# A change to a kernel

A Trainium2 kernel in Tile for eight cores. Each change is traced through the code before it is run; then its result is given, and at the end why.

## The inputs

From the reference program:

~~~python
D_MODEL = 1024
BATCH = 1
SEQ = 256
DEPTH = 2
MIX_WIDTH = D_MODEL
GMLP_WIDTH = MIX_WIDTH // 2
N_GMLP_HEADS = 8
GMLP_HEAD_DIM = GMLP_WIDTH // N_GMLP_HEADS
CHUNK = 128
DIFF_WIDTH = MIX_WIDTH - GMLP_WIDTH
N_DIFF_HEADS = 4
DIFF_V_DIM = DIFF_WIDTH // N_DIFF_HEADS
DIFF_HEAD_DIM = DIFF_V_DIM // 2
BLOCK_Q = 128
IN_WIDTH = 2 * GMLP_WIDTH + 3 * DIFF_WIDTH
D_FF = ((8 * D_MODEL // 3 + 127) // 128) * 128
N_EXPERTS = 8
TOP_K = 2
D_FF_EXPERT = D_FF
N_DENSE = (DEPTH + 1) // 2
N_MOE = DEPTH // 2
N_MOD = 6
EPS = 1e-6
kernel_name = "hybrid_gmlp_diffattn_moe_adaln"
_drawn_inputs = setup_float32
def setup_float32(seed: int = 0) -> dict:
    key = jax.random.key(0)
    ks = jax.random.split(key, 32)
    f32 = jnp.float32
    nrm = lambda k, shape, s: jax.random.normal(k, shape, f32) * s
    D = D_MODEL
    return {
        "x": nrm(ks[0], (BATCH, SEQ, D), 1.0),
        "c": nrm(ks[1], (BATCH, D), 1.0),
        "w_ada": nrm(ks[2], (DEPTH, D, N_MOD * D), 0.5 * D ** -0.5),
        "b_ada": nrm(ks[3], (DEPTH, N_MOD * D), 0.02),
        "norm1_g": 1.0 + nrm(ks[4], (DEPTH, D), 0.02),
        "norm2_g": 1.0 + nrm(ks[5], (DEPTH, D), 0.02),
        "w_in": nrm(ks[6], (DEPTH, D, IN_WIDTH), D ** -0.5),
        "w_out": nrm(ks[7], (DEPTH, MIX_WIDTH, D), MIX_WIDTH ** -0.5),
        "gmlp_vnorm_g": 1.0 + nrm(ks[8], (DEPTH, GMLP_WIDTH), 0.02),
        "gmlp_ws": nrm(ks[9], (DEPTH, N_GMLP_HEADS, CHUNK, CHUNK), CHUNK ** -0.5),
        "gmlp_bs": 1.0 + nrm(ks[10], (DEPTH, N_GMLP_HEADS, CHUNK), 0.1),
        "lam_q1": nrm(ks[11], (DEPTH, DIFF_HEAD_DIM), 0.1),
        "lam_k1": nrm(ks[12], (DEPTH, DIFF_HEAD_DIM), 0.1),
        "lam_q2": nrm(ks[13], (DEPTH, DIFF_HEAD_DIM), 0.1),
        "lam_k2": nrm(ks[14], (DEPTH, DIFF_HEAD_DIM), 0.1),
        "diff_subln_g": 1.0 + nrm(ks[15], (DEPTH, DIFF_V_DIM), 0.02),
        "ffn_w_gate": nrm(ks[16], (N_DENSE, D, D_FF), D ** -0.5),
        "ffn_w_up": nrm(ks[17], (N_DENSE, D, D_FF), D ** -0.5),
        "ffn_w_down": nrm(ks[18], (N_DENSE, D_FF, D), D_FF ** -0.5),
        "w_router": nrm(ks[19], (N_MOE, D, N_EXPERTS), D ** -0.5),
        "moe_w_gate": nrm(ks[20], (N_MOE, N_EXPERTS, D, D_FF_EXPERT), D ** -0.5),
        "moe_w_up": nrm(ks[21], (N_MOE, N_EXPERTS, D, D_FF_EXPERT), D ** -0.5),
        "moe_w_down": nrm(ks[22], (N_MOE, N_EXPERTS, D_FF_EXPERT, D), D_FF_EXPERT ** -0.5),
        "final_g": 1.0 + nrm(ks[23], (D,), 0.02),
    }
def setup_float32(seed=0):
    import zlib
    import numpy as np
    out = dict(_drawn_inputs(seed))
    spreads = {}
    factors = {'norm1_g': 7.039,
     'norm2_g': 3.762,
     'gmlp_vnorm_g': 8.0,
     'lam_q1': 4.446,
     'lam_k1': 4.929,
     'lam_q2': 6.103,
     'lam_k2': 5.383,
     'diff_subln_g': 25.076,
     'final_g': 8.525}
    for name, (base, spread) in spreads.items():
        noise = np.random.default_rng([zlib.crc32(name.encode()), seed]).standard_normal(out[name].shape)
        drawn = base * np.exp(spread * noise) if base else spread * noise
        out[name] = __import__('jax').numpy.asarray(drawn.astype(out[name].dtype))
    for name, factor in factors.items():
        out[name] = (out[name] * factor).astype(out[name].dtype)
    return out
def setup_inputs():
    return {k: jnp.asarray(v).astype(jnp.bfloat16) for k, v in setup_float32(0).items()}
~~~

## The kernel

This version passes the check below. Parts that the changes do not touch are left out, as marked.

~~~python
import math
from concourse import bass, mybir
F32 = mybir.dt.float32
F16 = mybir.dt.float16
BF = mybir.dt.bfloat16
I32 = mybir.dt.int32
ACT = mybir.ActivationFunctionType
ALU = mybir.AluOpType
AX = mybir.AxisListType
ALLC = ("core_a", "core_b", "hbm")
G = [list(range(8))]
EPS = 1e-6
XS = 1.0 / 16.0
HS = 1.0 / 16.0
GC = 2.0 * 0.7978845608028654 * 0.044715
CAP = 96
NF = 22
# ... lines 18 to 21 left out
        "w_out": (None, None, ALLC),
        "gmlp_ws": (None, ALLC, None, None),
        "gmlp_bs": (None, ALLC, None),
        "gmlp_vnorm_g": (None, ALLC),
        "final_g": (ALLC,),
        "ffn_w_gate": (None, None, ALLC),
        "ffn_w_up": (None, None, ALLC),
        "ffn_w_down": (None, ALLC, None),
        "w_router": (None, ALLC, None),
        "moe_w_gate": (None, ALLC, None, None),
        "moe_w_up": (None, ALLC, None, None),
        "moe_w_down": (None, ALLC, None, None),
    }
# ... lines 35 to 46 stand in the diff
            return cc, cc.sems[i], cc.remote_dma_broadcast_einops(dst, src, remote_sem=cc.sems[i], repeat=pattern), dst
        def a2a(cc, i, dst, src, pattern="R p S f -> S p R f"):
            return cc, cc.sems[i], cc.remote_dma_broadcast_einops(dst, src, remote_sem=cc.sems[i], rearrange=pattern), dst
        def arrive(h):
            cc, sem, inc, dst = h
# ... lines 52 to 64 stand in the diff
        vecs = T([64, 128], BF, "vecs")
        S.dma_start(out=vecs[32:44, :], in_=ins["b_ada"][:, :].rearrange("l (k p) -> (l k) p", p=128))
        S.dma_start(out=vecs[0:16, :], in_=ins["norm1_g"][:, :].rearrange("l (k p) -> (l k) p", p=128))
        x_nat = T([128, 2, 1024], BF, "x_nat", "hid1")
        S.dma_start(out=x_nat[:], in_=ins["x"][0].rearrange("(t p) d -> p t d", p=128))
        S.dma_start(out=vecs[16:32, :], in_=ins["norm2_g"][:, :].rearrange("l (k p) -> (l k) p", p=128))
        S.dma_start(out=vecs[44:46, :], in_=ins["diff_subln_g"][:, :])
        S.dma_start(out=vecs[46:48, 0:64], in_=ins["gmlp_vnorm_g"][:, :])
        ws = T([128, 2, 128], BF, "ws")
        lamv = T([128, 4, 2, 64], BF, "lamv", "qT")
        bsB = T([64, 2, 128], BF, "bsB")
        wr = T([128, 8], BF, "wr")
        fgB = T([128, 128], BF, "fgB")
        wada = [None, None]
        win = [None, None]
        wo = [None, None]
        def load_ada(l):
            wada[l] = T([128, 8, 768], BF, f"wada{l}", "wada")
            src = ins["w_ada"][l].rearrange("(p j) f -> p j f", j=8)
            for h in range(2):
                sl = slice(384 * h, 384 * h + 384)
                bulk(wada[l][:, :, sl], src[:, :, sl])
        def load_in(l):
            win[l] = T([128, 8, 512], BF, f"win{l}", "win")
            wv = ins["w_in"][l].rearrange("(k p) f -> p k f", p=128)
            bulk(win[l][:, :, 384:512], wv[:, :, bass.ds((spid // 2) * 128 + 1536, 128)])
            bulk(win[l][:, :, 256:384], wv[:, :, bass.ds((spid // 2) * 128 + 1024, 128)])
            bulk(win[l][:, :, 64:128], wv[:, :, bass.ds(spid * 64 + 512, 64)])
            bulk(win[l][:, :, 128:256], wv[:, :, bass.ds((spid // 2) * 128 + 2048, 128)])
            bulk(win[l][:, :, 0:64], wv[:, :, bass.ds(spid * 64, 64)])
        def load_out(l):
            wo[l] = (T([64, 8, 128], BF, f"woa{l}", "woa"), T([128, 4, 128], BF, f"wob{l}", "wob"))
            bulk(wo[l][0][:], ins["w_out"][l, 0:512].rearrange("(h p) f -> p h f", p=64))
            bulk(wo[l][1][:], ins["w_out"][l, 512:1024].rearrange("(h p) f -> p h f", p=128))
        fgu = T([128, 2, 8, 352], BF, "fgu")
        fg, fu = fgu[:, 0], fgu[:, 1]
        fd = T([128, 3, 1024], BF, "fd")
        mg = T([128, 8, NF * 128], BF, "mg")
        mu = T([128, 8, NF * 128], BF, "mu")
        def load_gu(f):
            sl = slice(f * 256, f * 256 + 256)
            for dst, n in ((mg, "moe_w_gate"), (mu, "moe_w_up")):
                for k in (0, 4):
# ... lines 108 to 120 stand in the diff
        V.memset(eps_c[:], EPS)
        ident_f = T([128, 128], F32, "ident_f")
        GP.memset(ident_f[:], 0.0)
        GP.affine_select(out=ident_f[:], in_=ident_f[:], compare_op=ALU.not_equal, fill=1.0, base=0, pattern=[[-1, 128]], channel_multiplier=1)
        ident_b = T([128, 128], BF, "ident_b")
# ... lines 126 to 133 stand in the diff
        iota_i = T([128, 3 * CAP], I32, "iota_i", "sq")
        GP.iota(iota_i[:], pattern=[[1, 3 * CAP]], base=1, channel_multiplier=0)
        iota = T([128, 3 * CAP], F32, "iota")
        V.tensor_copy(iota[:], iota_i[:])
        band = T([128, 384], BF, "band", "eva")
        GP.memset(band[:], 0.0)
        GP.affine_select(out=band[:], in_=band[:], compare_op=ALU.is_ge, fill=-1e30, base=128, pattern=[[-1, 384]], channel_multiplier=1)
        vpid = V.partition_id()
        maskb = T([128, 256], BF, "maskb")
        V.tensor_copy(maskb[:], band[:, bass.ds((1 - vpid % 2) * 128, 256)])
        ones8 = T([64, 128], F32, "ones8")
        V.memset(ones8[:], 0.125)
        sel8 = T([64, 8], F32, "sel8")
        V.tensor_reduce(out=sel8[:], in_=ident_f[0:64, 0:64].rearrange("p (r e) -> p e r", e=8), axis=AX.X, op=ALU.add)
        GP.dma_start(out=ws[:], in_=ins["gmlp_ws"][:, 0].rearrange("l t s -> t l s"))
        for i, n in enumerate(("lam_q1", "lam_k1", "lam_q2", "lam_k2")):
            GP.dma_start(out=lamv[:, i], in_=ins[n][:, :].unsqueeze(0).broadcast_to([128, 2, 64]))
        GP.dma_start(out=bsB[:], in_=ins["gmlp_bs"][:, 0, :].unsqueeze(0).broadcast_to([64, 2, 128]))
        GP.dma_start(out=wr[:], in_=ins["w_router"][0])
        GP.dma_start(out=fgB[:], in_=ins["final_g"][:].unsqueeze(0).broadcast_to([128, 128]))
        ps = PS((128, 64), BF)
        PE.transpose(ps[:, 0:48], vecs[0:48, :], ident_b[0:48, 0:48])
        vT = T([128, 64], F32, "vT")
        V.tensor_scalar(out=vT[:, 0:32], in0=ps[:, 0:32], scalar1=XS, scalar2=None, op0=ALU.mult)
        V.tensor_copy(vT[:, 32:46], ps[:, 32:46])
        V.tensor_copy(vT[0:64, 46:48], ps[0:64, 46:48])
        lam_init = [0.8 - 0.6 * math.exp(-0.3 * l) for l in range(2)]
        def sigmoid_neg(out, in_, scale=1.0, bias=None):
            if bias is None:
                S.activation(out, in_, ACT.Exp, scale=scale)
# ... lines 164 to 194 stand in the diff
            g1 = T([128, 8], F32, f"gs1_{l}")
            V.scalar_tensor_tensor(out=g1[:], in0=mf[:, 8:16], scalar=1.0, in1=vT[:, 8 * l : 8 * l + 8], op0=ALU.add, op1=ALU.mult)
            g2 = T([128, 8], F32, f"gs2_{l}")
            V.scalar_tensor_tensor(out=g2[:], in0=mf[:, 32:40], scalar=1.0, in1=vT[:, 16 + 8 * l : 24 + 8 * l], op0=ALU.add, op1=ALU.mult)
            h1 = T([128, 8], F16, f"shh1_{l}")
            V.tensor_copy(h1[:], mf[:, 0:8])
            h2 = T([128, 8], F16, f"shh2_{l}")
            V.tensor_copy(h2[:], mf[:, 24:32])
            ow = T([128, 5], F32, f"own{l}")
            V.tensor_copy(ow[:, 0:1], mf[:, bass.ds(vpid + 16, 1)])
            V.tensor_copy(ow[:, 1:2], mf[:, bass.ds(vpid + 40, 1)])
            V.tensor_copy(ow[:, 2:3], g1[:, bass.ds(vpid, 1)])
            V.tensor_copy(ow[:, 3:4], g2[:, bass.ds(vpid, 1)])
# ... lines 208 to 214 stand in the diff
        V.memset(eps_x[:], EPS * XS * XS)
        NX = 1024.0 / (XS * XS)
        xT = T([128, 8, 256], BF, "xT", "recv")
        ssq0 = T([128, 2], F32, "ssq0")
        sqj = T([128, 1024], F32, "sqj", "part")
        for t in range(2):
            ps = PS((128, 8, 128), BF)
            for k in range(8):
# ... lines 223 to 229 stand in the diff
        rsB = T([128, 256], F32, "rsB")
        rs_of(rsP[:], ssq0[:], NX, eps_x)
        ps = PS((128, 256))
        for t in range(2):
            diag = T([128, 128], F32, "diag", bufs=2)
            V.tensor_scalar(out=diag[:], in0=ident_f[:], scalar1=rsP[:, t : t + 1], scalar2=None, op0=ALU.mult)
            PE.matmul(ps[:, t * 128 : (t + 1) * 128], ones_f[:], diag[:], start=True, stop=True)
        V.tensor_copy(rsB[:], ps[:])
        modulation_use(0)
        xh = T([128, 8, 256], F16, "xh")
        xl = T([128, 8, 256], F16, "xl")
        for k in range(8):
            if k % 2:
# ... lines 243 to 255 stand in the diff
        V.tensor_tensor(out=nlam[:], in0=le[:, 1], in1=le[:, 0], op=ALU.subtract)
        for l in range(2):
            V.tensor_scalar(out=nlam[:, l : l + 1], in0=nlam[:, l : l + 1], scalar1=-lam_init[l], scalar2=None, op0=ALU.add)
            V.tensor_scalar(out=vT[:, 44 + l : 45 + l], in0=vT[:, 44 + l : 45 + l], scalar1=1.0 - lam_init[l], scalar2=None, op0=ALU.mult)
        wsT = T([128, 2, 128], BF, "wsT")
        for l in range(2):
            ps = PS((128, 128), BF)
            PE.transpose(ps[:], ws[:, l, :], ident_b[:])
            V.tensor_copy(wsT[:, l, :], ps[:])
            GP.affine_select(out=wsT[:, l, :], in_=wsT[:, l, :], compare_op=ALU.is_ge, fill=0.0, base=0, pattern=[[1, 128]], channel_multiplier=-1)
        eva = T([64, 8, 256], F16, "eva")
# ... lines 267 to 279 stand in the diff
            bps = PS((128, 8))
            for n, (a, b) in enumerate(((256, 384), (0, 64))):
                for k in range(8):
                    PE.matmul(bps[0 : b - a, n : n + 1], W[:, k, a:b], shh1[l][:, k : k + 1], start=k == 0, stop=k == 7)
            bq[l] = T([128, 2], F32, f"bq{l}")
            V.tensor_scalar(out=bq[l][:, 0:1], in0=bps[:, 0:1], scalar1=0.125, scalar2=None, op0=ALU.mult)
            V.tensor_copy(bq[l][0:64, 1:2], bps[0:64, 1:2])
            shB = T([128, 8, 128], F16, "shB", "t1", 2)
            V.tensor_copy(shB[:], shh1[l][:].unsqueeze(2).broadcast_to([128, 8, 128]))
            bn = PS((128, 192))
            for k in range(8):
                PE.matmul(bn[:], shB[:, k, :], W[:, k, 64:256], start=k == 0, stop=k == 7)
            bnat[l] = T([128, 192], F32, f"bnat{l}", "bnat")
            V.tensor_copy(bnat[l][:], bn[:])
        def mixer(l, hook):
            W = win[l]
# ... lines 296 to 335 stand in the diff
            gss = T([128, 2], F32, "gss")
            for t in range(2):
                S.activation(gt[:, t, :], gg[:, t, :], ACT.Square, accum_out=gss[:, t : t + 1])
            rs_of(gss[:], gss[:], 64.0, eps_c)
# ... lines 340 to 352 stand in the diff
                va = T([64, 2, 128], F32, "va")
                V.scalar_tensor_tensor(
                    out=va[:], in0=vmp[0:64, :].rearrange("p (c t) -> p c t", c=2), scalar=vT[0:64, 46 + l : 47 + l],
                    in1=bsB[:, l, :].unsqueeze(1).broadcast_to([64, 2, 128]), op0=ALU.mult, op1=ALU.add)
# ... lines 357 to 393 stand in the diff
        st = T([8, 520], F32, "st")
        stg = T([64, 520], F32, "stg")
        GP.memset(st[:], 0.0)
        wrf = T([128, 8], F32, "wrf")
        GP.tensor_copy(wrf[:], wr[:])
        def stats(router=False):
            sq = T([128, 256], F32, "sq")
# ... lines 401 to 407 stand in the diff
                ps = PS((8, 260))
                PE.matmul(ps[:, 0:256], wrf[:], xf[:], start=True, stop=True)
                S.copy(st[:, 256:512], ps[:, 0:256])
# ... lines 411 to 417 stand in the diff
                PE.matmul(ps[:, t : t + 1], stg[:, t * 128 : (t + 1) * 128], ones8[:, 0:1], start=True, stop=True)
            rs_of(rsP[:], ps[:], NX, eps_x)
        def send_norm(scol, lo, extra=None):
            with group([xh[:], stg[:]] + ([xl[:]] if lo else []) + ([extra[0]] if extra else []), 3 if lo or extra else 2) as cc:
# ... lines 422 to 428 stand in the diff
                    hs.append(bcast(cc, 2, xl[:], lw[:]))
                hs.append(bcast(cc, 1, stg[:, 0:n], st[:, 0:n], "R e t -> S (R e) t"))
                if extra:
# ... lines 432 to 472 stand in the diff
            sg = T([128, 256], F32, "sg", bufs=2)
            sigmoid_neg(sg[0:n], t1[0:n, 0], -1.0)
            V.tensor_tensor(out=t1[0:n, 1], in0=ps[0:n, 1], in1=rs2[0:n], op=ALU.mult)
            V.scalar_tensor_tensor(out=t1[0:n, 1], in0=t1[0:n, 1], scalar=bg[0:n, ft, 1:2], in1=t1[0:n, 0], op0=ALU.add, op1=ALU.mult)
            V.tensor_tensor(out=hid0[0:n, ft, :], in0=t1[0:n, 1], in1=sg[0:n], op=ALU.mult)
        part = T([128, 2, 8, 128], F16, "part")
# ... lines 479 to 484 stand in the diff
                for b in range(0, 8, 4):
                    ps = PS((128, 4, 128))
                    for i in range(4):
                        for ft, (o, n) in enumerate(FT):
# ... lines 489 to 500 stand in the diff
                PE.matmul(ps[:, t * 128 : (t + 1) * 128], ident_h[:], recv[:, t, r, :], start=r == 0, stop=r == 7)
        V.scalar_tensor_tensor(out=x_own[:], in0=ps[:], scalar=g2s[:], in1=x_own[:], op0=ALU.mult, op1=ALU.add)
        md_spec = [(0, 4, "md0"), (4, 5, "fgu"), (9, 3, "fd"), (12, 6, "wada"), (18, 4, "win")]
        mds = [T([128, n, 1024], BF, f"md{a}", tg) for a, n, tg in md_spec]
        for (a, n, _), t in zip(md_spec, mds):
            for o in range(n):
                f = a + o
                bulk(t[:, o], ins["moe_w_down"][0, 0, f * 128 : (f + 1) * 128])
        def mdf(ft):
# ... lines 510 to 531 stand in the diff
        V.tensor_copy(sth[:], stg[:, 512:513].broadcast_to([64, 128]))
        ps = PS((128, 8))
        PE.matmul(ps[:], sth[:], sel8[:], start=True, stop=True)
        V.tensor_copy(lgb[:], ps[:])
        ps = PS((128, 2, 8))
        for t in range(2):
            PE.matmul(ps[:, t, :], stg[:, 256 + t * 128 : 256 + (t + 1) * 128], sel8[:], start=True, stop=True)
        lg = T([128, 2, 8], F32, "lg")
        m8 = T([128, 2, 8], F32, "m8")
        lo = T([128, 2, 2], F32, "lo")
        for t in range(2):
            V.scalar_tensor_tensor(out=lg[:, t, :], in0=ps[:, t, :], scalar=rsP[:, t : t + 1], in1=lgb[:], op0=ALU.mult, op1=ALU.add)
            V.max(out=m8[:, t, :], in_=lg[:, t, :])
        mask = T([128, 2], F32, "mask")
        V.tensor_tensor(out=mask[:], in0=lg[:, :, bass.ds(vpid, 1)].rearrange("p t o -> p (t o)"), in1=m8[:, :, 1], op=ALU.is_ge)
        maskh = T([128, 2], BF, "maskh")
        V.tensor_copy(maskh[:], mask[:])
        pos = PS((128, 4))
        PE.matmul(pos[:, 0:1], upper[:], maskh[:, 0:1], start=True, stop=True)
        PE.matmul(pos[:, 1:2], upper[:], maskh[:, 1:2], start=True, stop=False)
        PE.matmul(pos[:, 1:2], ones_b[:], maskh[:, 0:1], start=False, stop=True)
        PE.matmul(pos[:, 2:3], ones_b[:], maskh[:, 0:1], start=True, stop=False)
        PE.matmul(pos[:, 2:3], ones_b[:], maskh[:, 1:2], start=False, stop=True)
        posm = T([128, 2], F32, "posm")
        V.tensor_tensor(out=posm[:], in0=pos[:, 0:2], in1=mask[:], op=ALU.mult)
        cnt = T([1, 1], I32, "cnt")
        V.tensor_copy(cnt[:], pos[0:1, 2:3])
        V.tensor_tensor(out=lo[:, :, 0], in0=lg[:, :, bass.ds(vpid, 1)].rearrange("p t o -> p (t o)"), in1=m8[:, :, 0], op=ALU.subtract)
        V.tensor_tensor(out=lo[:, :, 1], in0=m8[:, :, 1], in1=m8[:, :, 0], op=ALU.subtract)
        S.activation(lo[:], lo[:], ACT.Exp)
        gate = T([128, 2], F32, "gate")
        V.tensor_scalar(out=gate[:], in0=lo[:, :, 1], scalar1=1.0, scalar2=None, op0=ALU.add)
        V.reciprocal(gate[:], gate[:])
        V.tensor_tensor(out=gate[:], in0=gate[:], in1=lo[:, :, 0], op=ALU.mult)
        shsel = shf2[1]
        def expert(p):
            slots = iota[:, p * CAP : (p + 1) * CAP]
            Pr = T([128, 2, CAP], F16, "Pr")
            Pg = T([128, 2, CAP], F16, "Pg")
            for t in range(2):
                V.tensor_scalar(out=Pr[:, t, :], in0=slots, scalar1=posm[:, t : t + 1], scalar2=rsP[:, t : t + 1], op0=ALU.is_equal, op1=ALU.mult)
            hs = T([128, 8, CAP], F16, "hs")
            for k0 in range(0, 8, 4):
                ps = PS((128, 4, CAP))
# ... lines 576 to 578 left out
                V.tensor_tensor(out=hs[:, k0 : k0 + 4, :], in0=ps[:], in1=shsel[:, k0 : k0 + 4].unsqueeze(2).broadcast_to([128, 4, CAP]), op=ALU.add)
            for t in range(2):
                V.tensor_scalar(out=Pg[:, t, :], in0=slots, scalar1=posm[:, t : t + 1], scalar2=gate[:, t : t + 1], op0=ALU.is_equal, op1=ALU.mult)
            PgT = T([CAP, 256], F16, "PgT")
            ps = PS((128, 256), F16)
            for t in range(2):
                PE.transpose(ps[0:CAP, t * 128 : (t + 1) * 128], Pg[:, t, :], ident_h[:])
            V.tensor_copy(PgT[:], ps[0:CAP, :])
            hid = T([128, NF, CAP], F16, "hid", "hid1")
            for f in range(0, NF, 2):
                ps = PS((128, 2, 2, CAP))
                for j in range(2):
                    for i, w in enumerate((mg, mu)):
# ... lines 592 to 596 left out
                sigmoid_neg(sg[:], gl[:], -1.0)
                V.scalar_tensor_tensor(out=gl[:], in0=ps[:, 1], scalar=HS, in1=gl[:], op0=ALU.mult, op1=ALU.mult)
                V.tensor_tensor(out=hid[:, f : f + 2, :], in0=gl[:], in1=sg[:], op=ALU.mult)
            od = [PS((128, 512)) for _ in range(2)]
            for ft in range(NF):
                for h in range(2):
                    PE.matmul(od[h][0:CAP, :], hid[:, ft, :], mdf(ft)[:, h * 512 : (h + 1) * 512], start=ft == 0, stop=ft == NF - 1)
            osel = T([CAP, 1024], F16, "osel")
            V.tensor_copy(osel[:, 0:512], od[0][0:CAP, :])
            S.copy(osel[:, 512:1024], od[1][0:CAP, :])
            for t in range(2):
                for b in range(0, 8, 4):
                    ps = PS((128, 4, 128))
                    for i in range(4):
                        PE.matmul(ps[:, i, :], osel[:, (b + i) * 128 : (b + i + 1) * 128], PgT[:, t * 128 : (t + 1) * 128], start=True, stop=True)
                    dst = part[:, t, b : b + 4, :]
                    if p:
                        V.tensor_tensor(out=dst, in0=ps[:], in1=dst, op=ALU.add)
                    else:
                        (V.tensor_copy if b == 0 else S.copy)(dst, ps[:])
        dg2 = T([128, 128], F16, "dg2")
        V.tensor_scalar(out=dg2[:], in0=ident_f[:], scalar1=own[1][:, 1:2], scalar2=1.0 / HS, op0=ALU.mult, op1=ALU.mult)
        fgS = T([128, 128], F32, "fgS", "oo")
        V.tensor_scalar(out=fgS[:], in0=fgB[:], scalar1=XS, scalar2=None, op0=ALU.mult)
# ... lines 621 to 625 left out
        with group([recv[:]], 2) as cc:
            hs = [a2a(cc, t, recv[:, t], part[:, t]) for t in range(2)]
# ... lines 628 to 630 left out
        yg = T([128, 2, 8, 65], F32, "yg", "eva")
        ynh = yn[:].bitcast(F16)
        ygh = yg[:].bitcast(F16)
        o_sb = T([128, 2, 8, 128], BF, "o_sb", "xh")
        with group([yg[:]], 2) as cc:
            hs = []
            for t in range(2):
                fx = PS((128, 128))
# ... lines 639 to 641 left out
                fj = T([128, 128], F32, "diag", bufs=2)
                S.activation(fj[:], fx[:], ACT.Square, accum_out=yn[:, t, 64:65])
                V.tensor_tensor(out=ynh[:, t, 0:128], in0=fx[:], in1=fgS[:], op=ALU.mult)
                hs.append(bcast(cc, t, yg[:, t], yn[:, t]))
# ... lines 646 to 648 left out
        for t in range(2):
            V.tensor_reduce(out=fs[:, t : t + 1], in_=yg[:, t, :, 64], axis=AX.X, op=ALU.add)
            rs_of(fs[:, t : t + 1], fs[:, t : t + 1], NX, eps_x)
            src = ygh[:, t, :, 0:128]
            if t == 0:
                V.tensor_scalar(out=o_sb[:, t], in0=src, scalar1=fs[:, t : t + 1], scalar2=None, op0=ALU.mult)
            else:
                V.tensor_scalar(out=o_sb[:, t, 0:5], in0=src[:, 0:5], scalar1=fs[:, t : t + 1], scalar2=None, op0=ALU.mult)
                S.activation(o_sb[:, t, 5:8], src[:, 5:8], ACT.Copy, scale=fs[:, t : t + 1])
            SY.dma_start(out=outs[0][0, t * 128 : (t + 1) * 128, :], in_=o_sb[:, t].rearrange("p r d -> p (r d)"))
~~~

## The check

Each version is built for the chip and then run in the instruction-level simulator with its race detector on. The run must end, and the outputs must be finite and agree with the reference within bounds. A version can fail by a data race, a semaphore race, a deadlock, NaN or inf, wrong values, a read of memory that it has not written, or a refusal by the build. The simulator fills memory that was never written with NaN and refuses most reads of bytes that still belong to an earlier tile. Tile gives a tile its slot at its first write; tiles of one tag take their slots in the order in which the code first writes them, while other ready work may be reordered; a deadlock over slots is found when the kernel is built.

## Change 1, to the kernel above

~~~diff
--- before.py
+++ after.py
@@ -35,12 +35,16 @@
 def kernel(tc, ins, outs):
     nc = tc.nc
     V, S, PE, GP, SY = nc.vector, nc.scalar, nc.tensor, nc.gpsimd, nc.sync
-    with tc.sbuf_pool(name="sb", bufs=1) as sb, tc.psum_pool(name="ps", bufs=8) as pp:
+    with tc.sbuf_pool(name="sb", bufs=1) as sb, tc.psum_pool(name="ps", bufs=7) as pp, tc.manual_schedule(engines={mybir.EngineType.PE}):
         S.preload_act_table_set("natural_log_exp_and_others")
         def T(shape, dt, name, tag=None, bufs=None):
             return sb.tile(shape, dt, name=name, tag=tag or name, bufs=bufs or 1)
         def PS(shape=(128, 512), dt=F32):
             return pp.tile(list(shape), dt, name="ps", tag="ps")
+        dum = pp.tile([128, 4, 128], F32, name="dum", tag="dum", bufs=1)
+        def warm(n):
+            for _ in range(n):
+                PE.matmul(dum[:], ones_b[:], ones_b[:].unsqueeze(1).broadcast_to([128, 4, 128]), start=True, stop=True)
         def group(dsts, n):
             return tc.collective(replica_groups=G, shared_outs=[d for d in dsts], sems=n)
         def bcast(cc, i, dst, src, pattern="R p f -> S p R f"):
@@ -52,13 +56,18 @@
             cc.wait_inc(sem, inc, acquire=[dst])
         def dep(a, b):
             tc.add_manual_dep(a.ins, b.ins.name, mybir.DependencyInfo(mybir.DependencyClass.Sync, mybir.DependencyReason.DATA), reason="order")
-        issued = []
-        def bulk(out, in_, back=3):
-            d = SY.dma_start(out=out, in_=in_)
-            if len(issued) >= back:
-                dep(d, issued[-back])
-            issued.append(d)
-            return d
+        issued, queue = [], []
+        def bulk(out, in_):
+            queue.append((out, in_))
+        def release(n=None, after=None, back=3):
+            for i in range(len(queue) if n is None else n):
+                out, in_ = queue.pop(0)
+                d = SY.dma_start(out=out, in_=in_)
+                if len(issued) >= back:
+                    dep(d, issued[-back])
+                if i == 0 and after is not None:
+                    dep(d, after)
+                issued.append(d)
         spid = SY.partition_id()
         c_sb = T([128, 8], BF, "c_sb")
         SY.dma_start(out=c_sb[:], in_=ins["c"][0, :].rearrange("(p j) -> p j", j=8))
@@ -108,13 +117,17 @@
                     bulk(dst[:, k : k + 4, sl], ins[n][0, 0].rearrange("(k p) f -> p k f", p=128)[:, k : k + 4, sl])
         load_ada(0)
         load_in(0)
+        release(4)
         load_out(0)
+        load_ada(1)
         for d, n in ((fg, "ffn_w_gate"), (fu, "ffn_w_up")):
             for k in (0, 4):
                 bulk(d[:, k : k + 4], ins[n][0].rearrange("(k p) f -> p k f", p=128)[:, k : k + 4])
         bulk(fd[:, 0:2], ins["ffn_w_down"][0, 0:256].rearrange("(k p) f -> p k f", p=128))
         bulk(fd[0:96, 2], ins["ffn_w_down"][0, 256:352])
-        load_ada(1)
+        ones_b = T([128, 128], BF, "ones_b")
+        V.memset(ones_b[:], 1.0)
+        warm(30)
         ones_f = T([128, 128], F32, "ones_f")
         V.memset(ones_f[:], 1.0)
         eps_c = T([128, 1], F32, "eps_c")
@@ -126,8 +139,6 @@
         V.tensor_copy(ident_b[:], ident_f[:])
         ident_h = T([128, 128], F16, "ident_h")
         V.tensor_copy(ident_h[:], ident_f[:])
-        ones_b = T([128, 128], BF, "ones_b")
-        V.memset(ones_b[:], 1.0)
         upper = T([128, 128], BF, "upper")
         GP.memset(upper[:], 1.0)
         GP.affine_select(out=upper[:], in_=upper[:], compare_op=ALU.is_ge, fill=0.0, base=0, pattern=[[1, 128]], channel_multiplier=-1)
@@ -164,31 +175,30 @@
             else:
                 S.activation(out, in_, ACT.Exp, scale=scale, bias=bias)
             S.activation(out, out, ACT.Ln, bias=1.0)
-            S.activation(out, out, ACT.Exp, scale=-1.0)
+            return S.activation(out, out, ACT.Exp, scale=-1.0)
         def rs_of(out, ssq, n, eps):
             p = out.shape[0]
             S.activation(out, ssq, ACT.Ln, scale=1.0 / n, bias=eps[0:p, :])
             S.activation(out, out, ACT.Exp, scale=-0.5)
         sc0 = T([128, 8], F32, "sc0")
         V.tensor_scalar(out=sc0[:], in0=c_sb[:], scalar1=-40.0, scalar2=None, op0=ALU.max)
-        sigmoid_neg(sc0[:], sc0[:], -1.0)
+        sc_last = sigmoid_neg(sc0[:], sc0[:], -1.0)
         scT = T([128, 8], F16, "scT")
         V.tensor_tensor(out=scT[:], in0=sc0[:], in1=c_sb[:], op=ALU.mult)
         gs1, gs2, shh1, shh2, own, shf2, mods_sb, m_sb = [], [], [], [], [], [], [], []
         def order(a, b):
             tc.add_manual_dep(a.ins, b.ins.name, mybir.DependencyInfo(mybir.DependencyClass.NoSync, mybir.DependencyReason.DATA), reason="order")
-        def modulation(l, last=None):
+        def modulation(l):
             ps = PS((128, 8))
             for i in range(6):
                 for j in range(8):
-                    mm = PE.matmul(ps[:, i : i + 1], wada[l][:, j, i * 128 : (i + 1) * 128], scT[:, j : j + 1], start=j == 0, stop=j == 7)
-                    if last is not None:
-                        order(mm, last)
+                    PE.matmul(ps[:, i : i + 1], wada[l][:, j, i * 128 : (i + 1) * 128], scT[:, j : j + 1], start=j == 0, stop=j == 7)
             m = T([128, 6], F32, f"m{l}")
-            V.tensor_tensor(out=m[:], in0=ps[:, 0:6], in1=vT[:, 32 + 6 * l : 38 + 6 * l], op=ALU.add)
+            op = V.tensor_tensor(out=m[:], in0=ps[:, 0:6], in1=vT[:, 32 + 6 * l : 38 + 6 * l], op=ALU.add)
             mods = T([128, 8, 6], F32, f"mods{l}")
             mods_sb.append(mods)
             m_sb.append(m)
+            return op
         def modulation_use(l):
             mods = mods_sb[l]
             mf = mods[:].rearrange("p r i -> p (r i)")
@@ -208,7 +218,8 @@
             V.tensor_copy(ow[:, 4:5], mf[:, bass.ds(vpid + 24, 1)])
             gs1.append(g1), gs2.append(g2), shh1.append(h1), shh2.append(h2), own.append(ow)
             shf2.append(mf[:, 24:32])
-        modulation(0)
+        m0 = modulation(0)
+        release(9, m0)
         with group([mods_sb[0][:]], 1) as cc:
             arrive(bcast(cc, 0, mods_sb[0][:], m_sb[0][:]))
         eps_x = T([128, 1], F32, "eps_x")
@@ -223,7 +234,8 @@
                 PE.transpose(ps[:, k, :], x_nat[:, t, k * 128 : (k + 1) * 128], ident_b[:])
             (V.tensor_copy if t == 0 else S.copy)(xT[:, :, t * 128 : (t + 1) * 128], ps[:])
         for t in range(2):
-            S.activation(sqj[:], x_nat[:, t, :], ACT.Square, accum_out=ssq0[:, t : t + 1])
+            sqi = S.activation(sqj[:], x_nat[:, t, :], ACT.Square, accum_out=ssq0[:, t : t + 1])
+            order(sqi, sc_last)
         x_own = T([128, 256], F32, "x_own")
         V.tensor_copy(x_own[:], xT[:, bass.ds(vpid, 1), :].rearrange("p o t -> p (o t)"))
         rsP = T([128, 2], F32, "rsP")
@@ -243,13 +255,15 @@
                 S.activation(xh[:, k, :], xT[:, k, :], ACT.Copy, scale=gs1[0][:, k : k + 1])
             else:
                 V.tensor_scalar(out=xh[:, k, :], in0=xT[:, k, :], scalar1=gs1[0][:, k : k + 1], scalar2=None, op0=ALU.mult)
+        warm(6)
         for k in range(8):
-            V.scalar_tensor_tensor(out=xl[:, k, :], in0=xT[:, k, :], scalar=gs1[0][:, k : k + 1], in1=xh[:, k, :], op0=ALU.mult, op1=ALU.subtract)
+            xli = V.scalar_tensor_tensor(out=xl[:, k, :], in0=xT[:, k, :], scalar=gs1[0][:, k : k + 1], in1=xh[:, k, :], op0=ALU.mult, op1=ALU.subtract)
         lp = T([128, 2, 2, 64], F32, "lp", "kT")
         GP.tensor_tensor(out=lp[:, 0], in0=lamv[:, 0], in1=lamv[:, 1], op=ALU.mult)
         GP.tensor_tensor(out=lp[:, 1], in0=lamv[:, 2], in1=lamv[:, 3], op=ALU.mult)
         ls = T([128, 2, 2], F32, "ls")
-        V.tensor_reduce(out=ls[:], in_=lp[:], axis=AX.X, op=ALU.add)
+        lsi = V.tensor_reduce(out=ls[:], in_=lp[:], axis=AX.X, op=ALU.add)
+        order(lsi, xli)
         le = T([128, 2, 2], F32, "le")
         S.activation(le[:], ls[:], ACT.Exp)
         nlam = T([128, 2], F32, "nlam")
@@ -267,13 +281,13 @@
         evb = T([128, 8, 128], F16, "evb")
         qm = T([128, 2, 128], F32, "qm")
         GP.memset(qm[:], 0.0)
-        def gelu(out, x, tmp, clamp):
+        def gelu(out, x, tmp, clamp, eng=V):
             S.activation(tmp, x, ACT.Square)
             V.scalar_tensor_tensor(out=tmp, in0=tmp, scalar=1.0 / 0.044715, in1=x, op0=ALU.add, op1=ALU.mult)
             if clamp:
                 V.tensor_scalar(out=tmp, in0=tmp, scalar1=-40.0 / GC, scalar2=None, op0=ALU.max)
             sigmoid_neg(tmp, tmp, -GC)
-            V.tensor_tensor(out=out, in0=x, in1=tmp, op=ALU.mult)
+            eng.tensor_tensor(out=out, in0=x, in1=tmp, op=ALU.mult)
         bq, bnat = [None, None], [None, None]
         def mixer_bias(l):
             W = win[l]
@@ -296,40 +310,45 @@
             kp = PS((128, 256))
             qp = PS((128, 256))
             up = PS((128, 256))
-            sp = [PS((128, 256)) for _ in range(2)]
-            for i, src in enumerate((xh, xl)):
+            nat = [PS((128, 192)) for _ in range(2)]
+            def qk(i, src):
                 for k in range(8):
                     PE.matmul(kp[:], W[:, k, 384:512], src[:, k, :], start=i == 0 and k == 0, stop=i == 1 and k == 7)
                 for k in range(8):
                     PE.matmul(qp[:], W[:, k, 256:384], src[:, k, :], start=i == 0 and k == 0, stop=i == 1 and k == 7)
-            for m in range(2):
-                PE.matmul(sp[m][:], ident_b[:], maskb[:], start=True, stop=False)
+            qk(0, xh)
+            if l == 1:
+                norm_rs(True)
+            vb = T([128, 2, 128], F16, "vb")
+            gv = T([128, 2, 64], F32, "gv")
+            for t in range(2):
+                for k in range(8):
+                    PE.matmul(nat[t][:], xh[:, k, t * 128 : (t + 1) * 128], W[:, k, 64:256], start=k == 0, stop=k == 7)
+            if l == 0:
+                mixer_bias(0)
+            qk(1, xl)
+            for k in range(8):
+                PE.matmul(up[0:64, :], W[:, k, 0:64], xh[:, k, :], start=k == 0, stop=k == 7)
+            for t in range(2):
+                V.scalar_tensor_tensor(out=gv[:, t, :], in0=nat[t][:, 0:64], scalar=rsP[:, t : t + 1], in1=bnat[l][:, 0:64], op0=ALU.mult, op1=ALU.add)
             kT = T([128, 256], F32, "kT")
             V.tensor_tensor(out=kT[:], in0=kp[:], in1=rsB[:], op=ALU.mult)
             qT = T([128, 128], F32, "qT")
             qd = bass.ds((vpid % 2) * 128, 128)
             V.tensor_tensor(out=qT[:], in0=qp[:, qd], in1=rsB[:, qd], op=ALU.mult)
-            if l == 0:
-                mixer_bias(0)
             S.activation(qm[0:64, 0, :], qT[0:64, :], ACT.Identity, bias=bq[l][0:64, 0:1], scale=0.125)
             V.tensor_scalar(out=qm[64:128, 1, :], in0=qT[64:128, :], scalar1=0.125, scalar2=bq[l][64:128, 0:1], op0=ALU.mult, op1=ALU.add)
             mx = T([128, 2], F32, "mx")
             pe = T([128, 2, 256], F16, "pe")
             Z = T([128, 2], F32, "Z")
+            sp = [PS((128, 256)) for _ in range(2)]
+            for m in range(2):
+                PE.matmul(sp[m][:], ident_b[:], maskb[:], start=True, stop=False)
             for m in range(2):
                 PE.matmul(sp[m][:], qm[:, m, :], kT[:], start=False, stop=True)
                 V.tensor_reduce(out=mx[:, m : m + 1], in_=sp[m][:], axis=AX.X, op=ALU.max, negate=True)
                 S.activation(pe[:, m, :], sp[m][:], ACT.Exp, bias=mx[:, m : m + 1], accum_out=Z[:, m : m + 1])
-            vb = T([128, 2, 128], F16, "vb")
-            gv = T([128, 2, 64], F32, "gv")
-            for t in range(2):
-                ps = PS((128, 192))
-                for k in range(8):
-                    PE.matmul(ps[:], xh[:, k, t * 128 : (t + 1) * 128], W[:, k, 64:256], start=k == 0, stop=k == 7)
-                V.scalar_tensor_tensor(out=gv[:, t, :], in0=ps[:, 0:64], scalar=rsP[:, t : t + 1], in1=bnat[l][:, 0:64], op0=ALU.mult, op1=ALU.add)
-                V.scalar_tensor_tensor(out=vb[:, t, :], in0=ps[:, 64:192], scalar=rsP[:, t : t + 1], in1=bnat[l][:, 64:192], op0=ALU.mult, op1=ALU.add)
-            for k in range(8):
-                PE.matmul(up[0:64, :], W[:, k, 0:64], xh[:, k, :], start=k == 0, stop=k == 7)
+            hook()
             gg = T([128, 2, 64], F32, "gg")
             gt = T([128, 2, 64], F32, "gt")
             gelu(gg[:], gv[:], gt[:], True)
@@ -340,13 +359,36 @@
             vn = T([128, 2, 64], F16, "vn")
             for t in range(2):
                 V.tensor_scalar(out=vn[:, t, :], in0=gg[:, t, :], scalar1=gss[:, t : t + 1], scalar2=None, op0=ALU.mult)
+            u1 = T([64, 256], F32, "u1")
+            V.tensor_tensor(out=u1[:], in0=up[0:64, :], in1=rsB[0:64, :], op=ALU.mult)
+            GP.tensor_scalar(out=u1[:], in0=u1[:], scalar1=bq[l][0:64, 1:2], scalar2=-7.0, op0=ALU.add, op1=ALU.max)
+            u2 = T([64, 256], F32, "u2")
+            ut = T([64, 256], F32, "ut")
+            gelu(u2[:], u1[:], ut[:], False, GP)
             with group([eva[:], evb[:]], 2) as cc:
-                u1 = T([64, 256], F32, "u1")
-                V.tensor_tensor(out=u1[:], in0=up[0:64, :], in1=rsB[0:64, :], op=ALU.mult)
-                V.tensor_scalar(out=u1[:], in0=u1[:], scalar1=bq[l][0:64, 1:2], scalar2=-7.0, op0=ALU.add, op1=ALU.max)
-                u2 = T([64, 256], F32, "u2")
-                ut = T([64, 256], F32, "ut")
-                gelu(u2[:], u1[:], ut[:], False)
+                for t in range(2):
+                    V.scalar_tensor_tensor(out=vb[:, t, :], in0=nat[t][:, 64:192], scalar=rsP[:, t : t + 1], in1=bnat[l][:, 64:192], op0=ALU.mult, op1=ALU.add)
+                pT = T([128, 2, 2, 128], F16, "pT")
+                op = PS((128, 2, 128))
+                V.reciprocal(Z[:], Z[:])
+                V.tensor_tensor(out=Z[:, 1:2], in0=Z[:, 1:2], in1=nlam[:, l : l + 1], op=ALU.mult)
+                for m in range(2):
+                    tp = PS((128, 2, 128), F16)
+                    for t in range(2):
+                        PE.transpose(tp[:, t, :], pe[:, m, t * 128 : (t + 1) * 128], ident_h[:])
+                    (S.copy if m == 0 else V.tensor_copy)(pT[:, m], tp[:])
+                for m in range(2):
+                    for t in range(2):
+                        PE.matmul(op[:, m, :], pT[:, m, t, :], vb[:, t, :], start=t == 0, stop=t == 1)
+                o0 = T([128, 128], F32, "o0")
+                V.tensor_scalar(out=o0[:], in0=op[:, 0, :], scalar1=Z[:, 0:1], scalar2=None, op0=ALU.mult)
+                oo = T([128, 128], F32, "oo")
+                V.scalar_tensor_tensor(out=oo[:], in0=op[:, 1, :], scalar=Z[:, 1:2], in1=o0[:], op0=ALU.mult, op1=ALU.add)
+                oss = T([128, 1], F32, "oss")
+                S.activation(o0[:], oo[:], ACT.Square, accum_out=oss[:])
+                rs_of(oss[:], oss[:], 128.0, eps_c)
+                on = T([128, 128], F16, "on")
+                V.tensor_scalar(out=on[:], in0=oo[:], scalar1=oss[:], scalar2=None, op0=ALU.mult)
                 vmp = PS((128, 256))
                 for t in range(2):
                     PE.matmul(vmp[0:64, t * 128 : (t + 1) * 128], vn[:, t, :], wsT[:, l, :], start=True, stop=True)
@@ -357,37 +399,20 @@
                 pa = T([64, 256], F16, "pa")
                 V.tensor_tensor(out=pa[:], in0=va[:].rearrange("p c t -> p (c t)"), in1=u2[:], op=ALU.mult)
                 ha = bcast(cc, 0, eva[:], pa[:])
-                tp = PS((128, 2, 2, 128), F16)
-                pT = T([128, 2, 2, 128], F16, "pT")
-                op = PS((128, 2, 128))
-                for m in range(2):
-                    for t in range(2):
-                        PE.transpose(tp[:, m, t, :], pe[:, m, t * 128 : (t + 1) * 128], ident_h[:])
-                    (S.copy if m == 0 else V.tensor_copy)(pT[:, m], tp[:, m])
-                    for t in range(2):
-                        PE.matmul(op[:, m, :], pT[:, m, t, :], vb[:, t, :], start=t == 0, stop=t == 1)
-                V.reciprocal(Z[:], Z[:])
-                V.tensor_tensor(out=Z[:, 1:2], in0=Z[:, 1:2], in1=nlam[:, l : l + 1], op=ALU.mult)
-                o0 = T([128, 128], F32, "o0")
-                V.tensor_scalar(out=o0[:], in0=op[:, 0, :], scalar1=Z[:, 0:1], scalar2=None, op0=ALU.mult)
-                oo = T([128, 128], F32, "oo")
-                V.scalar_tensor_tensor(out=oo[:], in0=op[:, 1, :], scalar=Z[:, 1:2], in1=o0[:], op0=ALU.mult, op1=ALU.add)
-                oss = T([128, 1], F32, "oss")
-                S.activation(o0[:], oo[:], ACT.Square, accum_out=oss[:])
-                rs_of(oss[:], oss[:], 128.0, eps_c)
-                on = T([128, 128], F16, "on")
-                V.tensor_scalar(out=on[:], in0=oo[:], scalar1=oss[:], scalar2=None, op0=ALU.mult)
+                warm(4)
                 tp = PS((128, 128), F16)
                 PE.transpose(tp[:], on[:], ident_h[:])
                 pb = T([128, 128], F16, "pb")
-                V.tensor_scalar(out=pb[:], in0=tp[:], scalar1=vT[:, 44 + l : 45 + l], scalar2=None, op0=ALU.mult)
+                pbi = V.tensor_scalar(out=pb[:], in0=tp[:], scalar1=vT[:, 44 + l : 45 + l], scalar2=None, op0=ALU.mult)
                 hb = bcast(cc, 1, evb[:], pb[:])
                 arrive(ha)
                 arrive(hb)
+            release(3, pbi)
+            warm(2)
             yp = PS((128, 256))
             for h in range(8):
-                last = PE.matmul(yp[:], wo[l][0][:, h, :], eva[:, h, :], start=h == 0, stop=False)
-            hook(last)
+                PE.matmul(yp[:], wo[l][0][:, h, :], eva[:, h, :], start=h == 0, stop=False)
+            warm(3)
             for h in range(4):
                 PE.matmul(yp[:], wo[l][1][:, h, :], evb[:, 2 * h : 2 * h + 2, :], start=False, stop=h == 3)
             V.scalar_tensor_tensor(out=x_own[:], in0=yp[:], scalar=own[l][:, 0:1], in1=x_own[:], op0=ALU.mult, op1=ALU.add)
@@ -401,7 +426,7 @@
             S.activation(sq[:], x_own[:], ACT.Square)
             ps = PS((8, 256))
             PE.matmul(ps[:], ones_f[:, 0:8], sq[:], start=True, stop=True)
-            V.tensor_copy(st[:, 0:256], ps[:])
+            last = V.tensor_copy(st[:, 0:256], ps[:])
             if router:
                 xf = T([128, 256], F32, "xf", "u1")
                 V.tensor_scalar(out=xf[:], in0=x_own[:], scalar1=own[1][:, 3:4], scalar2=None, op0=ALU.mult)
@@ -411,7 +436,7 @@
                 ps = PS((8, 260))
                 PE.matmul(ps[:, 0:1], wrf[:], own[1][:, 4:5], start=True, stop=True)
                 S.copy(st[:, 512:513], ps[:, 0:1])
-            return 520 if router else 256
+            return (520 if router else 256), last
         def rs_col():
             ps = PS((128, 2))
             for t in range(2):
@@ -422,7 +447,7 @@
                 hi = T([128, 256], F16, "hi")
                 V.tensor_scalar(out=hi[:], in0=x_own[:], scalar1=scol, scalar2=None, op0=ALU.mult)
                 hs = [bcast(cc, 0, xh[:], hi[:])]
-                n = stats()
+                n, last = stats()
                 if lo:
                     lw = T([128, 256], F16, "lw")
                     V.scalar_tensor_tensor(out=lw[:], in0=x_own[:], scalar=scol, in1=hi[:], op0=ALU.mult, op1=ALU.subtract)
@@ -432,41 +457,44 @@
                     hs.append(bcast(cc, 2, extra[0], extra[1]))
                 for h in hs:
                     arrive(h)
+            return last
+        def norm_rs(col):
             ps = PS((128, 256))
             PE.matmul(ps[:], ones8[:], stg[:, 0:256], start=True, stop=True)
             rs_of(rsB[:], ps[:], NX, eps_x)
-            if lo:
+            if col:
                 rs_col()
         FT = [(0, 128), (128, 128), (256, 96)]
         bg = T([128, 3, 2], F32, "bg")
         GP.memset(bg[:], 0.0)
-        def ffn_bias(last):
+        def ffn_bias():
             bp = PS((128, 8))
             for ft, (o, n) in enumerate(FT):
                 for i, w in enumerate((fg, fu)):
                     for k in range(8):
-                        mm = PE.matmul(bp[0:n, 2 * ft + i : 2 * ft + i + 1], w[:, k, o : o + n], shh2[0][:, k : k + 1], start=k == 0, stop=k == 7)
-                        order(mm, last)
+                        PE.matmul(bp[0:n, 2 * ft + i : 2 * ft + i + 1], w[:, k, o : o + n], shh2[0][:, k : k + 1], start=k == 0, stop=k == 7)
             for ft, (o, n) in enumerate(FT):
                 V.tensor_copy(bg[0:n, ft, :], bp[0:n, 2 * ft : 2 * ft + 2])
             V.tensor_scalar(out=bg[:, :, 1], in0=bg[:, :, 1], scalar1=HS, scalar2=None, op0=ALU.mult)
-            modulation(1, last)
+            modulation(1)
         mixer(0, ffn_bias)
         load_in(1)
-        load_gu(0)
-        load_gu(1)
         load_out(1)
-        for f in range(2, NF // 2):
+        for f in range(NF // 2):
             load_gu(f)
-        send_norm(own[0][:, 3:4], False, (mods_sb[1][:], m_sb[1][:]))
+        last = send_norm(own[0][:, 3:4], False, (mods_sb[1][:], m_sb[1][:]))
+        release(10, last)
+        warm(6)
         rs2 = T([128, 256], F32, "rs2", "osel")
-        V.tensor_scalar(out=rs2[:], in0=rsB[:], scalar1=HS, scalar2=None, op0=ALU.mult)
         hid0 = T([128, 3, 256], F16, "hid0", "hs")
         for ft, (o, n) in enumerate(FT):
             ps = PS((128, 2, 256))
             for i, w in enumerate((fg, fu)):
                 for k in range(8):
                     PE.matmul(ps[0:n, i, :], w[:, k, o : o + n], xh[:, k, :], start=k == 0, stop=k == 7)
+            if ft == 0:
+                norm_rs(False)
+                V.tensor_scalar(out=rs2[:], in0=rsB[:], scalar1=HS, scalar2=None, op0=ALU.mult)
             t1 = T([128, 2, 256], F32, "t1", bufs=2)
             V.tensor_tensor(out=t1[0:n, 0], in0=ps[0:n, 0], in1=rsB[0:n], op=ALU.mult)
             V.tensor_scalar(out=t1[0:n, 0], in0=t1[0:n, 0], scalar1=bg[0:n, ft, 0:1], scalar2=-40.0, op0=ALU.add, op1=ALU.max)
@@ -479,6 +507,7 @@
         recv = T([128, 2, 8, 128], F16, "recv")
         g2s = T([128, 1], F32, "g2s")
         V.tensor_scalar(out=g2s[:], in0=own[0][:, 1:2], scalar1=1.0 / HS, scalar2=None, op0=ALU.mult)
+        warm(5)
         with group([recv[:]], 2) as cc:
             hs = []
             for t in range(2):
@@ -489,12 +518,14 @@
                             down = PE.matmul(
                                 ps[:, i, :], fd[0:n, ft, (b + i) * 128 : (b + i + 1) * 128], hid0[0:n, ft, t * 128 : (t + 1) * 128],
                                 start=ft == 0, stop=ft == 2)
-                    (V.tensor_copy if b == 0 else S.copy)(part[:, t, b : b + 4, :], ps[:])
+                    last = (V.tensor_copy if b == 0 else S.copy)(part[:, t, b : b + 4, :], ps[:])
                 hs.append(a2a(cc, t, recv[:, t], part[:, t]))
             for h in hs:
                 arrive(h)
+        release(3, last)
         modulation_use(1)
         mixer_bias(1)
+        warm(2)
         ps = PS((128, 256))
         for t in range(2):
             for r in range(8):
@@ -510,22 +541,26 @@
             for (a, n, _), t in zip(md_spec, mds):
                 if a <= ft < a + n:
                     return t[:, ft - a]
-        send_norm(own[1][:, 2:3], True)
-        mixer(1, lambda last: None)
+        last = send_norm(own[1][:, 2:3], True)
+        release(12, last)
+        warm(7)
+        mixer(1, lambda: warm(3))
         xn = T([128, 8, 256], F16, "xn", "xl")
         dg = T([128, 128], F32, "dg", "o0")
         V.tensor_scalar(out=dg[:], in0=ident_f[:], scalar1=own[1][:, 3:4], scalar2=None, op0=ALU.mult)
         with group([stg[:], xn[:]], 2) as cc:
-            n = stats(True)
+            n, _ = stats(True)
             h0 = bcast(cc, 0, stg[:, 0:n], st[:, 0:n], "R e t -> S (R e) t")
             ps = PS((128, 256))
             for t in range(2):
                 PE.matmul(ps[:, t * 128 : (t + 1) * 128], x_own[:, t * 128 : (t + 1) * 128], dg[:], start=True, stop=True)
             hn = T([128, 256], F16, "hi")
-            S.copy(hn[:], ps[:])
+            last = S.copy(hn[:], ps[:])
             h1 = bcast(cc, 1, xn[:], hn[:])
             arrive(h0)
             arrive(h1)
+        release(None, last)
+        warm(6)
         rs_col()
         lgb = T([128, 8], F32, "lgb")
         sth = T([64, 128], F32, "sth")
~~~

### Trace

1. The diff, hunk by hunk.
 - Pool `ps` goes from 8 to 7 buffers. `dum` takes one bank under its own tag, `warm(n)` is new, and PE gets a manual schedule.
 - `bulk` now only appends to `queue`. `release(n, after)` pops from the front and issues the DMAs.
 - `release(4)` follows `load_in(0)`. `load_ada(1)` moves ahead of the `fg`/`fu`/`fd` loads. `ones_b` moves up and `warm(30)` is added.
 - `sigmoid_neg` and `modulation` return instructions. `release(9, m0)` follows `modulation(0)`.
 - Order edges on `sqi` and `lsi` are added, with `warm(6)`.
 - `gelu` gets an engine argument.
 - The mixer is reordered: `nat[0..1]` stay live, `norm_rs(True)` runs inside for l=1, `sp` comes later, `hook()` runs after the scores, and `u1` goes partly to GpSimd. `tp` is split in two, and `release(3, pbi)` comes near the end.
 - `stats` returns a pair. `norm_rs` is split out of `send_norm`.
 - `ffn_bias()` loses its order argument. Loads for layer 1 are queued, and releases of 10, 3, 12 and all follow.

2. Banks. `dum` is `[128, 4, 128]` F32, 2048 bytes, one bank; with 7 `ps` slots that makes 8. Its matmul operands are `ones_b` `[128,128]` and a 512-column broadcast, giving 512 outputs, which fits one bank. `dum` is read by nobody, and each write has `start=True`. `ones_b` is written by `V.memset(ones_b[:], 1.0)` before `warm(30)`. This closes.

3. Do seven slots suffice in `mixer(0)` with PE in program order? First writes go `kp`, `qp`, `nat[0]`, `nat[1]`, then `bps`, `bn` from `mixer_bias(0)`, then `up`: seven live. `sp[0]` needs an eighth, but `bps` and `bn` are freed by Vector copies, and `kp`, `qp` by the `kT`, `qT` reads; none of these depends on `sp`. After `sp`, the live tiles are `nat` x2, `up`, `sp` x2; the hook adds `bp` and the modulation `ps`, seven again. `u1` frees `up` ahead of the group, and in the group the `vb` reads free `nat`, before `tp`, `tp`, `op`, `vmp`. For l=1, `norm_rs(True)` takes two while `kp`, `qp` are live, four in all. No cycle appears.

4. GpSimd operands. `GP.tensor_scalar(out=u1[:], in0=u1[:], ...)` uses `u1` and `bq`, both SBUF. The PSUM read of `up` stays on Vector. `GP.tensor_tensor` in `gelu` has `u1`, `ut`, `u2`, all SBUF. The Trainium skill's PSUM page bars GpSimd from PSUM, and no such operand occurs.

5. `norm_rs`. In layer 1, `rsB` and `rsP` are rewritten after `qk(0, xh)` is traced, and read afterwards by `kT`, `qT`, `gv`. In the feed-forward, `norm_rs(False)` runs at `ft == 0` before `t1` and `rs2` are used. `stg` is filled by the arrived broadcast. Each reader has its writer in front.

6. Queue contents, counted. `load_ada(0)` appends 2 (h=0,1). `load_in(0)` appends 5: columns 384:512, 256:384, 64:128, 128:256, 0:64. `release(4)` issues both ada halves and the first two `win` pieces; 3 remain. `load_out(0)` appends 2, making 5. `load_ada(1)` appends 2, making 7. The `fg`, `fu` loop appends 4, in the order `fg[0:4]`, `fg[4:8]`, `fu[0:4]`, `fu[4:8]`, making 11. `fd` appends 2, making 13.

7. `release(9, m0)` pops nine: 3 pieces of `win`, 2 of `w_out`, 2 of `wada1`, then `fg[0:4]` and `fg[4:8]`. Left in the queue: `fu[0:4]`, `fu[4:8]`, `fd[:, 0:2]`, `fd[0:96, 2]`. The slot reuse of `wada1` is in order, since its first write is traced after the matmuls of `modulation(0)`. `win` is complete before `mixer(0)`.

8. Who writes `fu` before its first read? The first read is in `ffn_bias`: `for i, w in enumerate((fg, fu))`, then `PE.matmul(bp[0:n, 2 * ft + i : ...], w[:, k, o : o + n], shh2[0][:, k : k + 1], ...)`. First trips at ft=0: i=0, k=0..7 read `fg`, written. Then i=1, k=0 reads `fu[:, 0, 0:128]`. A middle trip, ft=1, k=4, reads `fu[:, 4, 128:256]`; the last, ft=2, k=7, reads `fu[:, 7, 256:352]`.

9. When is `ffn_bias` called? `mixer(0, ffn_bias)` runs `hook()` directly after the score loop, before `with group([eva[:], evb[:]], 2)`. The next pop is `release(3, pbi)`, after that group. Is there another release between `release(9, m0)` and the hook? `release` is introduced by this diff, so unchanged left-out lines hold no call to it, and no added line there calls it. The queue still holds both `fu` pieces when the matmuls are traced.

10. Could the DMA run earlier in time anyway? It is created later in program order and writes bytes that the traced matmuls read, so the automatic dependency makes it wait for those reads. It also has `dep(d, after)` on `pbi`. The read comes first on every schedule. `fgu` is the first tile of its tag, which has one buffer, and the two `fg` DMAs fill only `fgu[:, 0]`; `fgu[:, 1]` has had no writer and holds the simulator's NaN fill.

11. Later releases, briefly. After `release(3, pbi)` only `fd[0:96, 2]` is left; layer 1 adds 5 + 2 + 44, and `release(10, last)` issues `fd`, all `win1`, all `w_out` 1 and two gate pieces. 42 remain, then 39 after `release(3, last)`. The 22 `md` pieces make 61, `release(12, last)` leaves 49, all released after `mixer(1)`. The 39 ahead exceed 12, so no `md` piece takes the `win` slot before layer 1 has read it. This closes.

12. Weighing. Banks, slot order, engine legality and the later queue counts hold up. The `fu` half of `fgu` is read 24 times in `ffn_bias` while its loads are unissued, on every schedule. The forecast is a read of never-written memory at the first `fu` matmul; NaN in `bg` would only be its consequence.

Verdict before the run: it reads memory that it has not written, or goes out of bounds (chance of passing: 4 in 100).

### Result

The version read memory that it had not written, or went out of bounds.

~~~text
concourse.bass_interp.WorkerFailure: Worker process crashed during simulation: 1 (exit code 1), 2 (exit code 1), 3 (exit code 1), 4 (exit code 1), 5 (exit code 1), 6 (exit code 1), 7 (exit code 1), 8 (exit code 1)
Worker 1 raised RuntimeError: Attempt to read data for sbuf tensor fgu_121 (id: 14) accessed memory that's uninitialized
(The other workers' errors are in this exception's `raised`, and on stderr.)
~~~

## Trying a fix

Steps 6 to 9 found it. Worker 1's `fgu_121` is the tile behind `fg` and `fu`; both `fu` pieces are loads ten and eleven, beyond `release(9, m0)`. Ahead of the hook must go three `win`, two `wada1` and four `fg`/`fu` pieces: exactly nine, once `load_out(0)` queues behind them.

~~~diff
--- before.py
+++ after.py
@@ -119,9 +119,9 @@
         load_in(0)
         release(4)
-        load_out(0)
         load_ada(1)
         for d, n in ((fg, "ffn_w_gate"), (fu, "ffn_w_up")):
             for k in (0, 4):
                 bulk(d[:, k : k + 4], ins[n][0].rearrange("(k p) f -> p k f", p=128)[:, k : k + 4])
+        load_out(0)
         bulk(fd[:, 0:2], ins["ffn_w_down"][0, 0:256].rearrange("(k p) f -> p k f", p=128))
         bulk(fd[0:96, 2], ins["ffn_w_down"][0, 256:352])
~~~

Nine loads now cover everything the hook reads. `release(3, pbi)` then issues both `w_out` pieces and `fd[:, 0:2]` before the `yp` matmuls, still leaving one load, so every later count stands and no pop meets an empty queue. `w_out` now waits for `pbi`, which does not depend on it. Tiles and space are unchanged. The remaining risk is a race in the reordered mixer, which the first fault could have hidden. Chance of passing: 84 in 100.

The patched version passed the check.

The patched version passed, so the patch cures the fault: the hook's nine pieces are issued before it. It gives up the earlier issue of `w_out`. The forecast's "`w_out` now waits for `pbi`" is true by edge only of its first piece (`if i == 0`). A separate release before `mixer(0, ffn_bias)` could also serve, with later counts redone. The patched version was not run on a chip.

## Why change 1 failed

The rule is that the writer of the bytes that a matmul reads must be traced before that read; it comes from the code and the message. Before the change each DMA was issued inside `bulk`, those of `fu` before `mixer(0)`. By the code a chip would be harmed too: the up bias in `bg` would be summed from whatever SBUF held (not run).

The trace in hindsight. The forecast before the run was right, by the right cause; steps 6 to 9 decided it. Step 11 is false in "leaves 49, all released after `mixer(1)`": `release(3, pbi)` inside `mixer(1)` pops 3 more, leaving 46; 12 + 3 = 15 is still below the 39 ahead, so its finding holds. Step 10 is false in "It also has `dep(d, after)` on `pbi`" for the second `fu` half: only the piece with `i == 0` gets that edge. Step 9 used left-out lines, soundly, since `release` is new. The patched version's pass supports the bank and slot account of step 3.

To carry over. When loads move from immediate issue into a queue released by count, number the pieces in order and check that each consumer is traced after the release that pops its last piece, above all where the same change moves a consumer earlier.
